# A change to a kernel

A Trainium2 kernel in raw Bass. Each change is traced through the code before it is run; then its result is given, and at the end why.

## The inputs

From the reference program:

~~~python
D_MODEL = 1024
BATCH = 1
SEQ = 256
DEPTH = 2
HEAD_DIM = 64
N_HEADS = D_MODEL // HEAD_DIM
N_HEADS_A = N_HEADS // 4
N_HEADS_B = N_HEADS // 4
N_HEADS_C = N_HEADS - N_HEADS_A - N_HEADS_B
WIDTH_A = N_HEADS_A * HEAD_DIM
WIDTH_B = N_HEADS_B * HEAD_DIM
WIDTH_C = N_HEADS_C * HEAD_DIM
DIFF_DIM = HEAD_DIM // 2
ROPE_THETA = 500000.0
ROPE_FRACTION = 4
Q_BLOCK = 128
MOBA_BLOCK = 256
MOBA_TOPK = 3
MOBA_Q_CHUNK = 32
DILATED_PATTERNS = ((128, 1), (512, 4), (2048, 16))
SW_BLOCK = 128
D_FF = ((8 * D_MODEL // 3 + 255) // 256) * 256
CONV_WIDTH = 3
EPS = 1e-6
NEG_INF = -1e30
DEPTH_2 = 1
SSM_WIDTH = D_MODEL // 2
SSM_GROUP = 16
SSM_GROUPS = SSM_WIDTH // SSM_GROUP
SSM_STATE = 64
DT_MIN = 1e-3
DT_MAX = 1e-1
ATTN_HEADS = 8
ATTN_KV_HEADS = 2
ATTN_WIDTH = ATTN_HEADS * HEAD_DIM
IDX_HEADS = 8
IDX_DIM = 32
TOPK_MAX = 256
ROPE_THETA_2 = 10000.0
NEG_BIG = -1e30
PEER_HEADS = 8
PEER_KEYS = 128
PEER_EXPERTS = PEER_KEYS * PEER_KEYS
PEER_KEY_DIM = 128
PEER_TOPK = 16
def setup_inputs(seed=0):
    out = dict(first_inputs(seed))
    for name, value in second_inputs(seed + 1).items():
        if name != "x":
            out[name + "_2"] = value
    return out
def setup_inputs(seed=0):
    import zlib
    import numpy as np
    out = dict(_drawn_inputs(seed))
    spreads = {}
    factors = {'a_re_2': 200.0,
     'norm_f_g_2': 22.961,
     'a_im_2': 32.4,
     'log_dt_2': 34.992,
     'b_re_2': 35.432,
     'b_im_2': 35.992,
     'c_re_2': 38.952,
     'c_im_2': 38.976}
    for name, (base, spread) in spreads.items():
        noise = np.random.default_rng([zlib.crc32(name.encode()), seed]).standard_normal(out[name].shape)
        drawn = base * np.exp(spread * noise) if base else spread * noise
        out[name] = __import__('jax').numpy.asarray(drawn.astype(out[name].dtype))
    for name, factor in factors.items():
        out[name] = (out[name] * factor).astype(out[name].dtype)
    return out
~~~

## The kernel

This version passes the check below. Parts that the changes do not touch are left out, as marked.

~~~python
import math
from contextlib import ExitStack
import numpy as np
import concourse.bass as bass
from concourse import mybir
F32 = mybir.dt.float32
F32R = mybir.dt.float32r
I32 = mybir.dt.int32
U32 = mybir.dt.uint32
BF16 = mybir.dt.bfloat16
ALU = mybir.AluOpType
ACTF = mybir.ActivationFunctionType
# ... lines 13 to 25 left out
K_ID, K_IOTA, K_MC, K_MD, K_CA, K_SA, K_CI, K_SI, K_INV, K_T = 0, 128, 256, 768, 1280, 1344, 1408, 1440, 1472, 1484
# ... lines 27 to 38 left out
    def up(self, *events):
        self.n += self.step
        for ev in events:
            self.values[ev] = self.n
        return self.sem
class Engine:
    def __init__(self, e, counting):
        self.e, self.counting, self.met = e, counting, {}
    def wait_ge(self, signal, *events):
        if not events:
            value = signal.n
        elif self.counting:
            value = 0
        else:
            value = max(signal.values[ev] for ev in events)
        if value > self.met.get(signal.name, 0):
            self.met[signal.name] = value
            self.e.wait_ge(signal.sem, value)
class Count:
    def then_inc(self, sem, n):
        return self
# ... lines 60 to 68 left out
def program(nc, x_d, pos_d, consts_d, smalls_d, win_d, wout_d, wup_d, wdown_d, rows_d, wu_d, wqkv_d, wqk_d, wga_d, wsm_d,
            wglu_d, wsu_d, wau_d, wout2_d, wpq_d, keys_d, ut_d, vt_d, out_d, spill_d):
    with ExitStack() as ctx:
# ... lines 72 to 75 left out
        ids = scoped(ctx, "ids", 128)
# ... lines 77 to 79 left out
        hw, sel_s = scoped(ctx, "hw", 2304), scoped(ctx, "sel_s", 2304)
# ... lines 81 to 85 left out
        con_s = scoped(early, "con", 1664)
# ... lines 87 to 105 left out
        proj = scoped(sc_2, "proj", 2128)[:, :].rearrange("p (t n) -> p t n", t=2)
# ... lines 107 to 109 left out
        BT = scoped(sc_2, "BT", 1024)[:, :].rearrange("p (j i s) -> p j i s", j=2, i=4)
        cw = scoped(sc_2, "cw", 1024)[:, :]
        gy = scoped(sc_2, "gy", 1024)[:, :].rearrange("p (i t) -> p i t", i=4)
# ... lines 113 to 121 left out
        banks = [ctx.enter_context(nc.psum_tensor(f"bank{i}", [128, 512], F32)) for i in range(8)]
        def signal(name, step=1):
            return Signal(ctx.enter_context(nc.semaphore(name)), name, step)
        pe_out, act_out, dve_out, pool_out = [signal(n) for n in ("pe_out", "act_out", "dve_out", "pool_out")]
# ... lines 126 to 166 left out
        held, halves_of, before, halved = [], [], {}, {}
# ... lines 168 to 183 left out
        for i in range(n_units):
            if i < 6:
                lower.append("pd"[i % 2])
            elif first["ut"] <= i < first["ut"] + J_GATE:
                lower.append("p")
            elif first["ut"] <= i < first["vt"]:
                lower.append("d")
            elif i in (first["win", 1] + 1, first["win", 1] + 3):
                lower.append("d")
            elif any(u <= i < u + 4 for u in normed):
                lower.append("p")
            elif i >= first["ut"]:
                lower.append("dp"[i % 2])
            elif i >= first["wpq"]:
                lower.append("dp"[i % 2])
            elif i in (first["wout2"] + 5, first["wout2"] + 7):
                lower.append("d")
            elif i >= first["wglu"]:
                lower.append("p")
            else:
# ... lines 204 to 206 left out
                elif first["wdown", L] <= i < first["wdown", L] + 6:
                    lower.append("p")
                elif first["wdown", L] + 6 <= i < first["wdown", L] + NTILE:
# ... lines 210 to 238 left out
        def con(c, n):
            return con_s[:, c - 128:c - 128 + n]
# ... lines 241 to 247 left out
        iota = con(K_IOTA, 128)
        maskC = con(K_MC, 512).rearrange("p (t k) -> p t k", t=2)
        maskD = con(K_MD, 512).rearrange("p (t k) -> p t k", t=2)
# ... lines 251 to 261 left out
        dt_, xr, th, rr, fr = [stat(16) for _ in range(5)]
        sn, cn, sh, e1, kr, ki = [stat(16) for _ in range(6)]
        t16 = [stat(16) for _ in range(4)]
        lam = [stat(1) for _ in range(DEPTH)]
# ... lines 266 to 268 left out
        rlam = [stat(4) for _ in range(2)]
# ... lines 270 to 291 left out
                    o = 64 * (h % 2)
                    maps1.append((t + 1, qkT[o:o + 64, 4 * g + h // 2, tcols(t)], qkT[o:o + 64, 4 * g + 2 + h // 2, 0:128 * t + 128],
                                  [qkv[:, k, 768 * g + 512 + 64 * h:768 * g + 576 + 64 * h] for k in range(2)],
                                  (maskC if g == CAUSAL else maskD)[:, t, 0:128 * t + 128], 0.125, out_bank[g][t], 256 * t + 64 * h, g))
        N_ATT = len(maps1)
        OPENING, L_EXPS = (0, 8, 10, 12, 13), (9, 11)
        STATES = (9, 10, 11)
        def held_by(maps, i):
            while i >= NB:
                i -= NB
                if maps[i]:
                    return i
            return None
        def score_bank(i):
            return i % 2 if i < 32 else 3 * (i % 2)
        def turn_bank(c):
            return 2 + c // 2 % 2 if c < 32 else 2
        def pair_of(maps, c):
            return [i for i in (c, c + 1) if 0 <= i < len(maps) and maps[i]]
        def turned_pair(maps, buf, c):
            n = 128 * maps[c][0]
            return [a.rearrange("p (i k) -> p i k", i=2)[:, :, 0:n] for a in
                    (buf[:, 2048 + 256 * (c % NB):2560 + 256 * (c % NB)], banks[turn_bank(c)][:, :])]
        att2 = tab_s[:, 0:3072]
        kk_s, ki_s = tab_s[:, 4096:4608], tab_s[:, 4608:4864]
        rel = [sel_s[:, 0:1024].rearrange("p (h s) -> p h s", h=8), tab_s[:, 0:2048].rearrange("p (h s) -> p h s", h=8)]
        sc = [sel_s[:, 1024 + 256 * t:1280 + 256 * t] for t in range(2)]
        mask2 = [sel_s[:, 1536 + 256 * t:1792 + 256 * t] for t in range(2)]
        ya = tab_s[:, 3072:4096].rearrange("p (t n) -> p t n", t=2)
        ropeQ_tmp = [gates[:, 0, 1024:1664], gates[:, 1, 1024:1664], tab_s[:, 0:640], tab_s[:, 4096:4736]]
# ... lines 322 to 331 stand in the diff
        Br = [ssb[:, 1024 + 512 * j:1536 + 512 * j].rearrange("p (n c) -> p n c", n=16) for j in range(2)]
        tmpb = ssb[:, 2048:2560].rearrange("p (n c) -> p n c", n=16)
        Cr, nCi = cw[:, 0:512], cw[:, 512:1024]
        nCr = gy[:, 2:4, :].rearrange("p i t -> p (i t)")
        prod, *turned_z = [a.rearrange("p (a b t) -> p a b t", a=2, b=2) for a in (ssb[:, 0:1024], ssb[:, 1024:2048], ssv[:, 512:1536])]
        w_in, z = [a.rearrange("p (a t) -> p a t", a=2) for a in (ssb[:, 2048:2560], ssv[:, 0:512])]
        dsk = sml(S_DSK, 4)
        kk2 = kk_s.rearrange("p (t h r d) -> p t h r d", t=2, h=2, r=2)
        ki4 = ki_s.rearrange("p (t r d) -> p t r d", t=2, r=4)
        srcs2 = [proj[:, :, 128 * j:128 * j + 128] for j in range(4)]
        srcs2 += [kk_s.rearrange("p (t c) -> p t c", t=2)[:, :, 128 * j:128 * j + 128] for j in range(2)]
        srcs2 += [proj[:, :, 768 + 128 * j:896 + 128 * j] for j in range(2)]
        srcs2 += [ki_s.rearrange("p (t c) -> p t c", t=2)]
        maps2 = []
        for t in range(2):
            for h in range(8):
                o = 64 * (h % 2)
                maps2.append((t + 1, qT2[o:o + 64, h // 2, tcols(t)], qT2[o:o + 64, 4 + h // 4, 0:128 * t + 128],
                              [proj[:, k, 640 + 64 * (h // 4):704 + 64 * (h // 4)] for k in range(2)],
                              mask2[t][:, 0:128 * t + 128], 0.125, 4 + t, 64 * h, t))
        H = H_s[:, :].rearrange("p (j t) -> p j t", j=128)
        R_AT = 16896
        assert R_AT >= 1664 + 896 + 8192 + 6144
        r_at = [R_AT]
        def RT(n):
            r_at[0] += n
            assert r_at[0] <= 32768
            return H_s[:, r_at[0] - n:r_at[0]]
        pqT = RT(4096).rearrange("p (n t) -> p n t", n=16)
        S = RT(4096).rearrange("p (t n c) -> p t n c", t=2, n=16)
# ... lines 362 to 370 left out
        sel = RT(256).rearrange("p (a n) -> p a n", a=2)
# ... lines 372 to 385 left out
        bank_of = {}
        def ps(*item):
            return banks[bank_of[item]][:, :]
# ... lines 389 to 401 left out
        def sp(q):
            q.e.dma_start(x[:, 1, :], x_d[:, 1, :]).then_inc(x1_in.up("x"), 16)
            for i in range(n_units):
# ... lines 405 to 407 left out
                elif j is not None:
# ... lines 409 to 415 left out
        def pe(p):
            emptied = [None] * 8
            turn = [0]
            def rot(of=range(8)):
                turn[0] += 1
                return list(of)[turn[0] % len(of)]
            def claim(b):
                if emptied[b]:
                    p.wait_ge(emptied[b][0], *emptied[b][1:])
# ... lines 425 to 441 left out
            def turned(st, src, ncol, ts, after, of=range(8)):
                for t in ts:
                    for k0, n in parts(st, 0, ncol // 4):
                        b = rot(of)
                        claim(b)
                        p.wait_ge(*after(t, k0 // 4))
                        for k in range(n):
                            m = p.e.transpose(banks[b][:, k * 128:k * 128 + 128], src[:, t, (k0 + k) * 128:(k0 + k + 1) * 128], ids[:, :])
                        m.then_inc(pe_out.up(("T", st, t, k0)), 1)
                        bank_of["T", st, t, k0] = b
                        emptied[b] = (dve_out, ("hT", st, t, k0))
            def turned_whole(st, src, ts):
                for t in ts:
                    for q in range(2):
                        b = rot()
                        claim(b)
                        p.wait_ge(dve_out, ("nrm", st, t))
                        for k in range(4):
                            m = p.e.transpose(banks[b][:, k * 128:k * 128 + 128], src[:, t, (4 * q + k) * 128:(4 * q + k + 1) * 128], ids[:, :])
                        m.then_inc(pe_out.up(("T", st, t, q)), 1)
                        bank_of["T", st, t, q] = b
                        emptied[b] = (dve_out if q else act_out, ("hT", st, t, q))
            def by_tokens(tag, units, n_slabs, cw, nu, kper, off, ready, empties, of=range(8), skew=(), between=None, at=(0, 1), whole=hTw):
                for n in range(n_slabs):
                    bs = [rot(of), rot(of)]
# ... lines 467 to 469 left out
                    for h, t in order:
# ... lines 471 to 475 left out
                        if h == 0:
                            claim(b)
# ... lines 478 to 486 left out
                        if h == nu - 1:
                            bank_of[tag, n, t] = b
                            emptied[b] = empties(n, t)
                            m.then_inc(pe_out.up(("mm", tag, n, t), ("used", i) if t else None), 1)
                        elif t:
# ... lines 492 to 494 left out
            def by_features(tag, u0, n_slabs, kt, c2, off, ready, empties):
                for n in range(n_slabs):
                    i = u0 + n
                    unit(i)
                    for c in range(c2):
                        b = rot()
                        claim(b)
# ... lines 502 to 508 left out
                        bank_of[tag, c2 * n + c] = b
                        emptied[b] = empties(c2 * n + c)
                        m.then_inc(pe_out.up(("mm", tag, c2 * n + c), ("used", i) if c == c2 - 1 else None), 1)
            def run(gen):
                for _ in gen:
                    pass
# ... lines 515 to 524 left out
            def scores(tag, maps, c, ready):
                pair = pair_of(maps, c)
                for i in pair:
                    claim(score_bank(i))
                    ready(i)
                for i in pair:
# ... lines 531 to 533 left out
                    emptied[b] = (dve_out, ("msk", tag, i))
            def weights_turned(tag, maps, buf, c):
                for i in pair_of(maps, c):
                    b = turn_bank(c)
                    if i == c:
                        claim(b)
                    p.wait_ge(act_out, ("ex", tag, i))
                    for k in range(maps[i][0]):
                        o = 1024 + 256 * (i % NB) + 128 * k
                        m = p.e.transpose(banks[b][:, 256 * (i % 2) + 128 * k:256 * (i % 2) + 128 * k + 128], buf[:, o:o + 128], ids[:, :])
                    if i > c:
                        m.then_inc(pe_out.up(("eT", tag, c)), 1)
                        emptied[b] = (act_out if c // 2 % 2 else dve_out, ("eTc", tag, c))
            def weighted(tag, maps, buf, c, ready=None):
                for i in pair_of(maps, c):
# ... lines 549 to 552 left out
                    if oc == 0:
                        claim(ob)
                    mm(banks[ob][:, oc:oc + 64], [(buf[:, 2048 + 256 * (i % NB) + 128 * k:2176 + 256 * (i % NB) + 128 * k], v[k]) for k in range(nk)]
                       ).then_inc(pe_out.up(("pv", tag, i)), 1)
            def kept_streaming(n, b):
                claim(b)
                for k in range(n):
                    p.e.transpose(banks[b][:, 128 * (k % 4):128 * (k % 4) + 128], ids[:, :], ids[:, :])
            p.wait_ge(id_in, "id")
            turned(("n", 0), mix, 8, (0, 1), lambda t, q: (dve_out, ("nrm", ("n", 0), t, q)))
            for L in range(DEPTH):
# ... lines 564 to 571 left out
                def qk_turned(js, of=(0, 1)):
                    for j in js:
                        b = rot(of)
                        claim(b)
                        p.wait_ge(pool_out if j // 4 else dve_out, ("rope", L, j // 4))
                        for s in range(2):
                            for t in range(2):
                                m = p.e.transpose(banks[b][:, s * 256 + t * 128:s * 256 + t * 128 + 128], qkv[:, t, qk_cols[j + s]:qk_cols[j + s] + 128], ids[:, :])
                        m.then_inc(pe_out.up(("qkT", L, j)), 1)
                        bank_of["qkT", L, j] = b
                        emptied[b] = (act_out if j // 2 % 2 else dve_out, ("qkT", L, j))
                def out_turned(g, of):
                    b = rot(of)
                    claim(b)
                    p.wait_ge(dve_out, ("mix", L, g))
                    for k in range(2):
                        for t in range(2):
                            m = p.e.transpose(banks[b][:, k * 256 + t * 128:k * 256 + t * 128 + 128], mix[:, t, 256 * g + 128 * k:256 * g + 128 * k + 128], ids[:, :])
                    m.then_inc(pe_out.up(("mT", L, g)), 1)
                    bank_of["mT", L, g] = b
                    emptied[b] = (dve_out, ("mT", L, g))
                def att_steps_of(c):
# ... lines 594 to 597 left out
                    if i in (7, 15):
                        emptied[maps1[i][6]] = (dve_out, ("mix", L, DIFF, i // 8, "ps"))
                    if i in (23, 31, 43):
                        emptied[maps1[i][6]] = (dve_out, ("mix", L, maps1[i][8]))
                def out_unit(j, halves, between=()):
                    n, h = WOUT[j]
                    i = first["wout", L] + j
                    for t in halves:
# ... lines 606 to 608 left out
                        if h == 0:
                            claim(b)
                        m = mm3(banks[b][:, :], [hT(("n",), 2 * h + k, tcols(t)) for k in range(2)], [unit_pair(i, k, 2, slice(0, 512)) for k in range(2)], h == 0, h == 3,
                                lambda k: p.wait_ge(dve_out, ("mT", L, h)))
                        if h == 3:
                            bank_of[("wout", L), n, t] = b
                            emptied[b] = (dve_out, ("xa", L, t, n))
                            m.then_inc(pe_out.up(("mm", ("wout", L), n, t), ("used", i) if t else None), 1)
                        elif t:
# ... lines 618 to 625 left out
                for k in range(24):
                    next(slabs)
# ... lines 628 to 656 left out
                for f in range(NTILE):
                    b = rot()
                    claim(b)
# ... lines 660 to 665 left out
                    bank_of["up", L, f] = b
                    emptied[b] = (dve_out, ("conv", L, f, 1))
                acc = [[rot() for _ in range(2)] for _ in range(2)]
                for f, t in down_order:
                    i = first["wdown", L] + f
                    if t == 0:
                        unit(i)
                    for n in range(2):
                        b = acc[t][n]
                        if f == 0:
                            claim(b)
                        p.wait_ge(pool_out, ("y", L, f))
                        m = mm3(banks[b][:, :], [(yTh[:, f, tcols(t)], yTl[:, f, tcols(t)])], [unit_pair(i, 0, 1, slice(n * 512, (n + 1) * 512))],
                                f == 0, f == NTILE - 1)
                        if f == NTILE - 1:
                            bank_of["down", L, t, n] = b
                            emptied[b] = (dve_out, ("xd", L, t, n))
                            m.then_inc(pe_out.up(("down", L, t, n), ("used", i) if t and n else None), 1)
                        elif t and n:
                            m.then_inc(pe_out.up(("used", i)), 1)
                if L == 0:
                    turned(("n", 1), mix, 8, (0,), lambda t, q: (dve_out, ("nrm", ("n", 1), t, q)), of=[b for b in range(8) if b not in acc[1]])
            turned_whole(("n", 2), hn2, (0, ))
            kept_streaming(30, rot())
            turned_whole(("n", 2), hn2, (1, ))
            def input_unit(c, of):
                i, b = of_kind["u"][c], rot(of)
                unit(i)
                claim(b)
                for k in range(8):
                    whole_at(("n", 2), 0, k // 4)
                    whole_at(("n", 2), 1, k // 4)
                    m = p.e.matmul(banks[b][:, 0:256], unit_whole(i, k, 8, tcols(0)), hTw[:, k, ALLC], start=k == 0, stop=k == 7)
# ... lines 699 to 714 stand in the diff
                yield from by_tokens("wga", of_kind["g"], 3, 512, 4, 2, 0, ready_whole(("n", 2)), lambda n, t: (act_out, ("ev", "wga", n, t)), of=low)
                yield from by_tokens("wga3", of_kind["g"][12:], 1, 512, 4, 2, 0, ready_whole(("n", 2)), lambda n, t: (act_out, ("ev", "wga", 3, t)), of=(5, 6))
            fill = {"q": by_tokens("wqkv", of_kind["q"], 2, 512, 4, 2, 0, ready_whole(("n", 2)), lambda n, t: (act_out, ("ev", "wqkv", n, t)), of=low),
                    "k": by_tokens("wqk", of_kind["k"], 1, 40, 1, 8, 0, ready_whole(("n", 2)), lambda n, t: (act_out, ("ev", "wqk", n, t)), of=low),
                    "g": gates_projected()}
            def state_in(m):
                pair = (2 * m, 2 * m + 1)
                for n in pair:
                    claim(4 + n % 2)
                p.wait_ge(dve_out, ("BT", 0))
                p.wait_ge(act_out, ("BT", 1), ("ev", "u", m // 2))
                for j in range(2):
                    for n in pair:
                        b, o = 4 + n % 2, 32 * (n % 4)
                        s = mm(banks[b][:, 256 * j:256 * j + 256], [(BT[o:o + 32, j, n // 4, :], uT[o:o + 32, n // 4, :])])
                        if j == 1:
                            s.then_inc(pe_out.up(("bu", n)), 1)
                            bank_of["bu", n] = b
                            emptied[b] = (dve_out, ("prod", n))
            def state_out(m):
                pair = (2 * m, 2 * m + 1)
                yb = 6 + m // 2 % 2
                if m % 2 == 0:
                    claim(yb)
                p.wait_ge(dve_out, "nCi")
                p.wait_ge(pool_out, ("prod", 2 * m + 1))
                for j, (l, a, b) in enumerate(((Cr, 0, 0), (nCr, 1, 1), (nCi, 0, 1), (nCi, 1, 0))):
                    for n in pair:
                        o = 32 * (n % 4)
                        s = p.e.matmul(banks[yb][o:o + 32, 0:256], l[:, 32 * n:32 * n + 32], turned_z[n % 2][:, a, b, :], start=j == 0, stop=j == 3, tile_position=(0, o))
                        if j == 3:
                            s.then_inc(pe_out.up(("ys", n)), 1)
                bank_of["ys", m // 2] = yb
                emptied[yb] = (dve_out, ("gy", m // 2))
            def queries_turned(j):
                b = rot(side)
                claim(b)
                if j < 4:
                    p.wait_ge(dve_out, "ropeQ")
                elif j == 4:
                    p.wait_ge(act_out, "dupK")
                elif j == 6:
                    p.wait_ge(pool_out, "ropeI")
                else:
                    p.wait_ge(act_out, "dupI")
                ns = min(2, 9 - j)
                for s in range(ns):
                    for t in range(2):
                        m = p.e.transpose(banks[b][:, s * 256 + t * 128:s * 256 + t * 128 + 128], srcs2[j + s][:, t, :], ids[:, :])
                m.then_inc(pe_out.up(("qT2", j)), 1)
                bank_of["qT2", j] = b
                emptied[b] = (act_out, ("qT2", j))
            def index_scores(i):
                pair = (i, i + 1)
                at = [rot(side), rot(side)]
                for b in at:
                    claim(b)
                p.wait_ge(act_out, ("qT2", 6), ("qT2", 8))
                for s in range(2):
                    for i, b in zip(pair, at):
                        t, h = idx_of[i]
                        nk, o = 128 * t + 128, 32 * h
                        m = mm(banks[b][:, nk * s:nk * s + nk], [(qT2[o:o + 32, 6 + s, tcols(t)], qT2[o:o + 32, 8, 0:nk])])
                        if s:
# ... lines 779 to 787 stand in the diff
                        next(fill[kind])
                    for j in Q_TURNS.get((m, f), ()):
                        queries_turned(j)
                    if (m, f) in IDX:
                        index_scores(IDX[m, f])
                if m < 7:
                    state_in(m + 1)
                    state_out(m)
            next(fill["g"])
            next(fill["g"])
            state_out(7)
            def glu(n):
                i, b = first["wglu"] + n, 7 - n
                unit(i)
                claim(b)
                p.wait_ge(act_out, "gelu")
                for c in range(2):
                    m = mm(banks[b][:, 256 * c:256 * c + 256], [(unit_whole(i, k, 4, tcols(c)), gy[:, k, :]) for k in range(4)])
                m.then_inc(pe_out.up(("used", i), ("glu", n)), 1)
                emptied[b] = (dve_out, ("glu", n))
            up = by_tokens("wsu", range(first["wsu"], n_units), 2, 512, 2, 2, 0, lambda t, k: p.wait_ge(dve_out, ("glu", k // 2)), lambda n, t: (dve_out, ("gs", n, t)), of=(6, 7), whole=gt2)
            def attention_up(t, n):
                b = 2 * t + n
                for h in range(2):
                    i = first["wau"] + 2 * n + h
                    if t == 0:
                        unit(i)
                    if h == 0:
                        claim(b)
                    p.wait_ge(act_out, ("hT", "ya", t))
                    for k in range(2):
                        m = p.e.matmul(banks[b][:, :], hTw[:, 2 * h + k, tcols(t)], unit_whole(i, k, 2, slice(0, 512)), start=h + k == 0, stop=h + k == 2)
                    if h == 1:
                        bank_of["wau", n, t] = b
                        emptied[b] = (dve_out, ("ga", n, t))
                        m.then_inc(pe_out.up(("mm", "wau", n, t), ("used", i) if t else None), 1)
                    elif t:
# ... lines 825 to 827 left out
            def ya_turned(t):
                b = 4 + t
                claim(b)
                p.wait_ge(dve_out, ("ya", t))
                for k in range(4):
                    m = p.e.transpose(banks[b][:, k * 128:k * 128 + 128], ya[:, t, k * 128:k * 128 + 128], ids[:, :])
                m.then_inc(pe_out.up(("T", "ya", t)), 1)
                emptied[b] = (act_out, ("hT", "ya", t))
            def me_turned(t):
                turned("me", gates, 8, (t, ), lambda t, q: (dve_out, ("me", 1, t)), of=range(8) if t else (0, 1, 6, 7, 0, 1, 6, 7))
            for c in range(0, 20, 2):
                scores("d", maps2, c, sel_ready)
                weights_turned("d", maps2, att2, c - 2)
                weighted("d", maps2, att2, c - 4)
                if c in (10, 18):
                    emptied[4 + c // 18] = (dve_out, ("ya", c // 18))
                if c in C_GATES:
                    next(fill["g"])
                if c == C_GLU:
                    run(fill["g"])
                    glu(0)
                    glu(1)
                if c in C_WSU:
                    next(up)
# ... lines 852 to 862 left out
            spare = rot()
# ... lines 864 to 868 left out
            for t in range(2):
                for n in range(0, 16, 4):
                    b = rot()
                    claim(b)
# ... lines 873 to 879 left out
                    bank_of["S", t, n] = b
                    emptied[b] = (act_out if n // 4 % 2 else dve_out, ("S", t, n))
            def hidden(j):
                i, b = first["ut"] + j, hid_bank(j)
                unit(i)
                claim(b)
                m = mm3(banks[b][:, 0:256], [unit_pair(i, k, 8, tcols(0)) for k in range(8)], [hT(("f", 2), k, ALLC) for k in range(8)], True, True, ready_both(("f", 2)))
                m.then_inc(pe_out.up(("used", i), ("hid", j)), 1)
                emptied[b] = (dve_out, ("HG", j)) if gated_before(j) else (act_out, ("H", j))
            def sel_turned(t):
                b = 2 + t
                claim(b)
                p.wait_ge(dve_out, ("picked", t))
                for j, src in enumerate((gt.rearrange("p h k -> p (h k)"), sel[:, 0, :], sel[:, 1, :])):
                    m = p.e.transpose(banks[b][:, j * 128:(j + 1) * 128], src, ids[:, :])
                m.then_inc(pe_out.up(("sel", t)), 1)
                emptied[b] = (dve_out, ("selG", t))
            def gates_of(g):
                b = gate_bank(g)
                claim(b)
# ... lines 900 to 905 left out
                emptied[b] = (dve_out, ("G", g))
            def down(js):
                for t in range(2):
                    for j in js:
# ... lines 910 to 913 left out
                        for n in range(2):
                            b = 4 + 2 * t + n
                            if j == 0:
                                claim(b)
# ... lines 918 to 921 left out
                            elif n and j == 127:
# ... lines 923 to 941 left out
        def act(a):
# ... lines 943 to 987 left out
            def weights_copied(tag, maps, buf, c):
                if pair_of(maps, c) and c // 2 % 2:
                    a.wait_ge(pe_out, ("eT", tag, c))
                    do(*turned_pair(maps, buf, c), ACTF.Copy, ("eTc", tag, c))
            load(x[:, 0, :], x_d[:, 0, :], x0_in, "x")
            load(ids[:, :], consts_d[:, 0:128], id_in, "id")
# ... lines 994 to 997 left out
            load(con_s[:, 0:K_W - 128], consts_d[:, 128:K_W], con_in, "con")
# ... lines 999 to 1003 left out
            for L in range(DEPTH):
# ... lines 1005 to 1012 left out
                def att_step(c):
                    for i in pair_of(maps1, c):
                        exps(("a", L), maps1, att, i)
                    weights_copied(("a", L), maps1, att, c - 2)
# ... lines 1017 to 1087 left out
                        do(cb[f % 4][half], ps("up", L, f)[:, 256 * half:256 * half + 256], ACTF.Identity, ("c", L, f, half), scale=col[:, 2:3], bias=col[:, 3:4])
# ... lines 1089 to 1094 left out
                for f, t in down_order:
# ... lines 1096 to 1099 left out
                    elif f == NTILE - 1:
# ... lines 1101 to 1119 left out
            a.wait_ge(pe_out, ("BT", 1))
            do(BT[:, 1], quad(ps("BT", 1)), ACTF.Copy, ("BT", 1))
            a.wait_ge(dve_out, ("phase", 1))
            do(tab_half[1], tab_half[1], ACTF.Sin, ("tab", 1), scale=SIN_SCALE)
            def queries():
                for n in range(2):
                    for h in range(4):
                        if h == 3:
                            for t in range(2):
                                a.wait_ge(pe_out, ("mm", "wqkv", n, t))
                                do(proj[:, t, n * 512:(n + 1) * 512], ps("wqkv", n, t), ACTF.Copy, ("ev", "wqkv", n, t))
                        yield
            def index_queries():
                for t in range(2):
                    a.wait_ge(pe_out, ("mm", "wqk", 0, t))
                    do(proj[:, t, 1024:1064], ps("wqk", 0, t)[:, 0:40], ACTF.Copy, ("ev", "wqk", 0, t))
# ... lines 1136 to 1143 left out
                                do(gates[:, t, n * 512:(n + 1) * 512], ps(*tag), ACTF.Sigmoid if n < 3 else ACTF.Copy, ("ev", "wga", n, t))
# ... lines 1145 to 1154 left out
            fill = {"q": queries(), "k": index_queries(), "g": gates_projected()}
            for m, f in [(m, f) for m in range(8) for f in range(len(FILL[m]))]:
                if (m, f) == (N_ROPE + 1, 1):
                    a.wait_ge(pool_out, "ropeI")
                    for t in range(2):
                        do(ki4[:, t], proj[:, t, 1024:1056].unsqueeze(1).broadcast_to([128, 4, 32]), ACTF.Copy, "dupI")
                    a.wait_ge(dve_out, "ropeQ")
                    a.wait_ge(pool_out, "ropeK")
                    for t in range(2):
                        kv = proj[:, t, 512:640].rearrange("p (h d) -> p h d", h=2)
# ... lines 1165 to 1168 left out
                else:
                    next(fill[FILL[m][f]])
                for j in Q_TURNS.get((m, f), ()):
# ... lines 1172 to 1175 left out
            a.wait_ge(dve_out, ("gy", 3))
            do(gy, gy, ACTF.Gelu_apprx_tanh, "gelu")
# ... lines 1178 to 1180 left out
            for c in range(0, 20, 2):
                if c == C_GLU:
                    for _ in fill["g"]:
                        pass
                for i in pair_of(maps2, c):
                    exps("d", maps2, att2, i)
                weights_copied("d", maps2, att2, c - 2)
                if c == C_GLU:
# ... lines 1189 to 1191 left out
                    for n in range(2):
                        a.wait_ge(pe_out, ("glu", n))
                        do(banks[7 - n][:, :], banks[7 - n][:, :], ACTF.Sigmoid, ("glu", n))
# ... lines 1195 to 1217 left out
                    do(S[:, t, n:n + 4, :], quad(ps("S", t, n)), ACTF.Copy, ("S", t, n))
# ... lines 1219 to 1266 left out
        def dve(v):
# ... lines 1268 to 1277 left out
            def tt(out, a, b, op, ev=None, alone=False):
                if not alone:
                    v.wait_ge(dve_out)
                v.e.tensor_tensor(out, a, b, op).then_inc(dve_out.up(ev), 1)
# ... lines 1282 to 1332 left out
            def opening():
                v.wait_ge(pos_in, "pos")
                v.wait_ge(con_in, "con")
                copy(posf, pos_i)
                a3 = ang.rearrange("p (t f) -> p t f", t=2)
                tt(a3, posf.unsqueeze(2).broadcast_to([128, 2, 12]), con(K_INV, 12).unsqueeze(1).broadcast_to([128, 2, 12]), ALU.mult)
# ... lines 1339 to 1402 left out
            def phase_tables(L):
                tv, ptmp = con(K_T, 256), headtmp.rearrange("p (n t) -> p n t", n=2)
# ... lines 1405 to 1415 left out
            def rope(u, half, cos, sin, tmp, ev):
                n = 2 * u.shape[2] * half
                per = tmp[0].shape[1] // n
                ts4 = [tmp[i // per][:, i % per * n:(i % per + 1) * n].rearrange("p (t u f) -> p t u f", t=2, u=u.shape[2]) for i in range(4)]
                x1, x2 = u[:, :, :, 0:half], u[:, :, :, half:2 * half]
                cb_ = cos.unsqueeze(2).broadcast_to([128, 2, u.shape[2], half])
                sb_ = sin.unsqueeze(2).broadcast_to([128, 2, u.shape[2], half])
                tt(ts4[0], x1, cb_, ALU.mult)
                tt(ts4[1], x2, sb_, ALU.mult, alone=True)
                tt(ts4[2], x2, cb_, ALU.mult, alone=True)
                tt(ts4[3], x1, sb_, ALU.mult, alone=True)
                tt(x1, ts4[0], ts4[1], ALU.subtract)
                tt(x2, ts4[2], ts4[3], ALU.add, ev)
            def masked(tag, maps, buf, i):
                nk, mask, scale, b = maps[i][0], maps[i][4], maps[i][5], score_bank(i)
                v.wait_ge(pe_out, ("sc", tag, i))
                if held_by(maps, i) is not None:
                    v.wait_ge(act_out, ("ex", tag, held_by(maps, i)))
                v.e.tensor_tensor_reduce(buf[:, 256 * (i % NB):256 * (i % NB) + 128 * nk], banks[b][:, 0:128 * nk], mask, -scale, 3e38, ALU.add, ALU.min,
                                         mx[:, i:i + 1]).then_inc(dve_out.up(("msk", tag, i)), 1)
            def weights_copied(tag, maps, buf, c):
                if pair_of(maps, c) and c // 2 % 2 == 0:
                    v.wait_ge(pe_out, ("eT", tag, c))
                    copy(*turned_pair(maps, buf, c), ("eTc", tag, c), alone=True)
# ... lines 1440 to 1470 left out
            for L in range(DEPTH):
# ... lines 1472 to 1502 left out
                def att_step(c):
                    for i in pair_of(maps1, c):
                        masked(("a", L), maps1, att, i)
                    weights_copied(("a", L), maps1, att, c - 2)
# ... lines 1507 to 1509 left out
                    for _ in range(2):
                        for g in later:
                            next(g, None)
# ... lines 1513 to 1524 left out
                for k in range(24):
# ... lines 1526 to 1529 left out
                    elif k == 0 or k % 4 == 3 and k > 3:
                        v.wait_ge(pe_out, ("mm", ("win", L), k // 4, 0))
                        copy(qkv[:, 0, k // 4 * 512:k // 4 * 512 + 512], ps(("win", L), k // 4, 0), ("ev", "win", L, k // 4, 0), alone=True)
                    if L == 0 and k in OPENING:
                        next(opening_, None)
                    qk_turned(QK_TURNS.get(k, ()))
                    stream(first["win", L] + k)
                    if L == 0 and k in STATES:
                        next(constants_, None)
                    if k == 3:
                        v.wait_ge(act_out, "cosP", ("ev", "win", L, 0, 1))
                        rope(view[DIFF], 4, cosp[:, :, 0:4], sinp[:, :, 0:4], spare, ("rope", L, DIFF))
# ... lines 1542 to 1576 left out
                for f in range(NTILE):
# ... lines 1578 to 1581 left out
                        bank = ps("up", L, f)[:, 256 * half:256 * half + 256]
# ... lines 1583 to 1585 left out
                    if L == 0 and f >= 2:
                        next(constants_, None)
                tables = phase_tables(L)
                for f, t in down_order:
                    if f >= 3:
                        next(tables, None)
# ... lines 1592 to 1629 left out
            tt(Br[0], Bb[0], krb, ALU.mult)
            tt(tmpb, Bb[1], kib, ALU.mult)
            tt(Br[0], Br[0], tmpb, ALU.subtract)
            tt(Br[1], Bb[1], krb, ALU.mult)
            tt(tmpb, Bb[0], kib, ALU.mult)
            tt(Br[1], Br[1], tmpb, ALU.add, "Br")
# ... lines 1636 to 1638 left out
            v.wait_ge(pe_out, ("BT", 0))
            copy(BT[:, 0], quad(ps("BT", 0)), ("BT", 0), alone=True)
            def skipped(n):
                i = n // 4
                v.wait_ge(pe_out, ("ys", n))
                stt(gy[:, i, :], uT[:, i, :], dsk[:, i:i + 1], ps("ys", i)[:, 0:256], ALU.mult, ALU.add, ("gy", i))
            def chosen():
                for t in range(2):
                    s_, m_ = sc[t][:, 0:128 * t + 128], mask2[t][:, 0:128 * t + 128]
                    for h in range(8):
                        r, wcol = rel[t][:, h, :], proj[:, t, 1056 + h:1057 + h]
# ... lines 1650 to 1655 left out
                            yield
                    stt(s_, s_, 0.0625, maskC[:, t, 0:128 * t + 128], ALU.mult, ALU.add)
                    for r in range(8):
                        v.wait_ge(dve_out)
                        v.e.max(m8, s_).then_inc(dve_out.up(), 1)
                        v.wait_ge(dve_out)
                        v.e.match_replace(s_, m8, s_, TAKEN).then_inc(dve_out.up(), 1)
                        yield
                    ts(m_, s_, -2e38, NEG, ALU.is_gt, ALU.mult)
                    tt(m_, m_, maskC[:, t, 0:128 * t + 128], ALU.add, ("sel", t))
            choice = chosen()
            def product(n):
                cs = tab_s[:, :].rearrange("p (a n t) -> p a n t", a=2, n=16)[:, :, n, :]
                csb = cs.unsqueeze(1).broadcast_to([128, 2, 2, 256])
                bv = ps("bu", n)[:, :].rearrange("p (a t) -> p a t", a=2)
                v.wait_ge(pe_out, ("bu", n))
                v.wait_ge(act_out, ("tab", n // 8))
                tt(prod, bv.unsqueeze(2).broadcast_to([128, 2, 2, 256]), csb, ALU.mult, ("prod", n))
            def products_summed(n):
                v.wait_ge(dve_out)
                tt(w_in[:, 0, :], prod[:, 0, 0, :], prod[:, 1, 1, :], ALU.add, ("w", n, 0), alone=True)
                tt(w_in[:, 1, :], prod[:, 1, 0, :], prod[:, 0, 1, :], ALU.subtract, ("w", n, 1), alone=True)
            def scanned(n):
                if n:
                    v.wait_ge(pool_out, ("prod", n - 1))
                for j in range(2):
                    v.wait_ge(dve_out, ("w", n, j))
                    v.e.tensor_tensor_scan(z[:, j, :], rr[:, n:n + 1].broadcast_to([128, 256]), w_in[:, j, :], 0.0, ALU.mult, ALU.add
                                           ).then_inc(dve_out.up(("z", n)), 1)
            product(0)
# ... lines 1686 to 1702 stand in the diff
            def gated_slab(tag, which, n, t):
                sl = gates[:, t, which * 1024 + n * 512:which * 1024 + (n + 1) * 512]
                v.wait_ge(pe_out, ("mm", tag, n, t))
                tt(sl, ps(tag, n, t)[:, :], sl, ALU.mult, ("ga" if which else "gs", n, t))
                if which:
                    s0 = gates[:, t, n * 512:(n + 1) * 512]
                    tt(s0, s0, sl, ALU.add, ("me", n, t))
            v.wait_ge(act_out, "gelu")
            for c in range(0, 20, 2):
# ... lines 1712 to 1726 stand in the diff
                if c in (10, 18):
                    t = c // 18
                    r = rden[:, 8 * t:8 * t + 8]
                    v.wait_ge(act_out, ("ex", "d", 8 * t + 7))
                    reciprocal(r, den[:, 8 * t:8 * t + 8])
                    v.wait_ge(pe_out, ("pv", "d", 8 * t + 7))
                    tt(ya[:, t, :].rearrange("p (h d) -> p h d", h=8), banks[4 + t][:, :].rearrange("p (h d) -> p h d", h=8),
                       r.unsqueeze(2).broadcast_to([128, 8, 64]), ALU.mult, ("ya", t))
                if c == C_WAU:
                    gated_slab("wau", 1, 0, 0)
            gated_slab("wau", 1, 1, 0)
            gated_slab("wau", 1, 0, 1)
            turned("me", (0, ), 2)
            gated_slab("wau", 1, 1, 1)
            turned("me", (1, ), 2)
            to_norm(("f", 2), "wout2", first["wout2"], first["row", "f", 2], gates[:, :, 1024:2048], ("xa", 2))
            for c in range(16):
                if c % 2 == 0:
                    v.wait_ge(pe_out, ("mm", "pq", c))
                    copy(pqT[:, c, :], ps("pq", c)[:, 0:256], ("ev", "pq", c), alone=True)
                stream(first["wpq"] + c)
            for t in range(2):
                for n in (0, 8):
                    v.wait_ge(pe_out, ("S", t, n))
                    copy(S[:, t, n:n + 4, :], quad(ps("S", t, n)), ("S", t, n), alone=True)
            stream(first["keys"])
            stream(first["keys"] + 1)
            def top16(values, index, s_, ev=None):
                v.wait_ge(dve_out)
                v.e.max(values[:, 0:8], s_).then_inc(dve_out.up(), 1)
# ... lines 1757 to 1764 left out
            def routing(t):
# ... lines 1766 to 1775 left out
                if t:
                    v.wait_ge(pe_out, ("sel", t - 1))
# ... lines 1778 to 1786 left out
                for c, pp in ((0, pa), (1, pb)):
# ... lines 1788 to 1791 left out
                    reduce_sum(sel[:, c, :].rearrange("p (h k) -> p h k", h=8), oh)
# ... lines 1793 to 1797 left out
            def sel_turned(t):
                bank = banks[2 + t]
                v.wait_ge(pe_out, ("sel", t))
# ... lines 1801 to 1824 left out
            for j in range(128):
                if j in J_SEL:
                    for _ in steps:
                        pass
# ... lines 1829 to 1831 left out
                next(steps, None)
                if j % 5 == 4:
                    next(steps, None)
# ... lines 1835 to 1870 left out
        def pool(g):
# ... lines 1872 to 1879 left out
            def tt(out, a, b, op, ev=None, alone=False):
                if not alone:
                    g.wait_ge(pool_out)
                g.e.tensor_tensor(out, a, b, op).then_inc(pool_out.up(ev), 1)
# ... lines 1884 to 1896 left out
            def rope(u, half, cos, sin, tmp, ev):
                n = 2 * u.shape[2] * half
                per = tmp[0].shape[1] // n
                ts4 = [tmp[i // per][:, i % per * n:(i % per + 1) * n].rearrange("p (t u f) -> p t u f", t=2, u=u.shape[2]) for i in range(4)]
                x1, x2 = u[:, :, :, 0:half], u[:, :, :, half:2 * half]
                cb_ = cos.unsqueeze(2).broadcast_to([128, 2, u.shape[2], half])
                sb_ = sin.unsqueeze(2).broadcast_to([128, 2, u.shape[2], half])
                tt(ts4[0], x1, cb_, ALU.mult)
                tt(ts4[1], x2, sb_, ALU.mult)
                tt(ts4[2], x2, cb_, ALU.mult)
                tt(ts4[3], x1, sb_, ALU.mult)
                tt(x1, ts4[0], ts4[1], ALU.subtract)
                tt(x2, ts4[2], ts4[3], ALU.add, ev)
# ... lines 1910 to 1914 left out
            for L in range(DEPTH):
# ... lines 1916 to 1921 left out
                for k in range(24):
                    if k < 23:
                        stream(first["win", L] + k)
                    if k in ROPES and ROPES[k] != DIFF:
                        g.wait_ge(dve_out, ("ev", "win", L, k // 4, 0), ("rope", L, DIFF))
                        g.wait_ge(act_out, "cosP", ("ev", "win", L, k // 4, 1))
                        rope(view[ROPES[k]], 8, cosp[:, :, 4:12], sinp[:, :, 4:12], spare, ("rope", L, ROPES[k]))
# ... lines 1929 to 1965 left out
            for n in range(16):
# ... lines 1967 to 1973 left out
                if n == 2 * N_ROPE + 1:
                    cosI = con(K_CI, 32).rearrange("p (t f) -> p t f", t=2)
                    sinI = con(K_SI, 32).rearrange("p (t f) -> p t f", t=2)
                    g.wait_ge(act_out, ("ev", "wqk", 0, 1))
                    rope(proj[:, :, 768:1056].rearrange("p t (u d) -> p t u d", d=32), 16, cosI, sinI, ropeI_tmp, "ropeI")
                    cosA = con(K_CA, 64).rearrange("p (t f) -> p t f", t=2)
                    sinA = con(K_SA, 64).rearrange("p (t f) -> p t f", t=2)
                    g.wait_ge(act_out, ("ev", "wqkv", 1, 1))
                    rope(proj[:, :, 512:640].rearrange("p t (u d) -> p t u d", d=64), 32, cosA, sinA, ropeK_tmp, "ropeK")
# ... lines 1983 to 2009 left out
        def _(e):
            sp(Engine(e, False))
        @block.scalar
        def _(e):
            act(Engine(e, False))
        @block.vector
        def _(e):
            dve(Engine(e, False))
        @block.tensor
        def _(e):
            pe(Engine(e, False))
        @block.gpsimd
        def _(e):
            pool(Engine(e, False))
def constants():
# ... lines 2025 to 2029 left out
    for t in range(2):
# ... lines 2031 to 2036 left out
        for dim, kc, ks in ((64, K_CA, K_SA), (32, K_CI, K_SI)):
# ... lines 2038 to 2042 left out
    for rot, o in ((8, 0), (16, 4)):
        h = rot // 2
        c[:, K_INV + o:K_INV + o + h] = np.power(np.float32(500000.0), -np.arange(h, dtype=np.float32) * 2.0 / rot)
# ... lines 2046 to 2052 left out
def layout(i):
# ... lines 2054 to 2076 left out
    up = np.asarray(i["w_up"]).reshape(DEPTH, 8, 128, 2, NTILE, 128)
# ... lines 2078 to 2083 left out
    a["wqkv"] = slabs(w2[:, 512:1536], 512)
# ... lines 2085 to 2108 left out
_ORDER = ["x", "pos", "consts", "smalls", "win", "wout", "wup", "wdown", "rows", "wu", "wqkv", "wqk", "wga", "wsm", "wglu", "wsu",
# ... lines 2110 to 2125 left out
~~~

## The check

Each version is built for the chip and then run in the instruction-level simulator with its race detector on. The run must end, and the outputs must be finite and agree with the reference within bounds. A version can fail by a data race, a semaphore race, a deadlock, NaN or inf, wrong values, a read of memory that it has not written, or a refusal by the build. The simulator fills memory that was never written with NaN and refuses most reads of bytes that still belong to an earlier tile.

## Change 1, to the kernel above

~~~diff
--- before.py
+++ after.py
@@ -322,10 +322,10 @@
         ropeI_tmp = [gates[:, 0, 1664:1952], gates[:, 1, 1664:1952], tab_s[:, 640:928], tab_s[:, 4736:5024]]
         ropeK_tmp = [gates[:, 0, 1536:1664], gates[:, 1, 1536:1664], tab_s[:, 928:1056], tab_s[:, 5024:5152]]
         N_ROPE, N_REL = 2, 7
-        Q_TURNS = {(3, 1): (8, 6), (3, 2): (0, 2), (4, 0): (4, )}
+        Q_TURNS = {(3, 1): (8, 6), (3, 2): (0, 2), (5, 2): (4, )}
         idx_of = [(t, h) for t in range(2) for h in range(4)]
         IDX = {(4, 0): 0, (4, 1): 2, (5, 0): 4, (5, 1): 6}
-        CHOICE = {8: 2, 9: 4, 10: 3, 11: 3, 12: 3, 13: 3, 14: 3, 15: 3}
+        CHOICE = {9: 4, 10: 3, 11: 3, 12: 1, 13: 3, 14: 3, 15: 3}
         C_GATES, C_GLU, C_WSU, C_WAU = (0, 2), 4, (6, 8, 12, 14), 16
         gt2 = ssb[:, 0:1024].rearrange("p (c t) -> p c t", c=4)
         Bb = [ssb[:, 512 * j:512 * j + 512].rearrange("p (n c) -> p n c", n=16) for j in range(2)]
@@ -699,16 +699,18 @@
                 m.then_inc(pe_out.up(("mm", "u", c), ("used", i)), 1)
                 bank_of["u", c] = b
                 emptied[b] = (act_out, ("ev", "u", c))
+            def b_turned():
+                for j in range(2):
+                    b = 6 + j
+                    claim(b)
+                    p.wait_ge(dve_out, "Br")
+                    for i in range(4):
+                        m = p.e.transpose(banks[b][:, i * 128:(i + 1) * 128], Br[j][:, 4 * i:4 * i + 4, :].rearrange("p n c -> p (n c)"), ids[:, :])
+                    m.then_inc(pe_out.up(("BT", j)), 1)
+                    bank_of["BT", j] = b
+                    emptied[b] = (act_out if j else dve_out, ("BT", j))
             input_unit(0, range(8))
-            for j in range(2):
-                b = rot()
-                claim(b)
-                p.wait_ge(dve_out, "Br")
-                for i in range(4):
-                    m = p.e.transpose(banks[b][:, i * 128:(i + 1) * 128], Br[j][:, 4 * i:4 * i + 4, :].rearrange("p n c -> p (n c)"), ids[:, :])
-                m.then_inc(pe_out.up(("BT", j)), 1)
-                bank_of["BT", j] = b
-                emptied[b] = (act_out if j else dve_out, ("BT", j))
+            turn[0] += 2
             low, side = [0, 1, 2, 3], (2, 3)
             def gates_projected():
                 low[:] = [0, 1]
@@ -779,9 +781,13 @@
                             m.then_inc(pe_out.up(("idx", i)), 1)
                             bank_of["idx", i] = b
                             emptied[b] = (act_out, ("rel", i))
+            next(fill["q"])
+            b_turned()
             state_in(0)
             for m in range(8):
                 for f, kind in enumerate(FILL[m]):
+                    if (m, f) == (0, 0):
+                        continue
                     if kind == "u":
                         input_unit((m + 1) // 2, low if m < 2 else side)
                     else:
@@ -1686,17 +1692,17 @@
             for n in range(16):
                 products_summed(n)
                 scanned(n)
+                if n == 2 * N_ROPE + 1:
+                    cosA = con(K_CA, 64).rearrange("p (t f) -> p t f", t=2)
+                    sinA = con(K_SA, 64).rearrange("p (t f) -> p t f", t=2)
+                    v.wait_ge(act_out, ("ev", "wqkv", 1, 1))
+                    rope(proj[:, :, 0:512].rearrange("p t (u d) -> p t u d", d=64), 32, cosA, sinA, [w[:, 0:512] for w in ropeQ_tmp], "ropeQ")
                 if n < 15:
                     product(n + 1)
                 if n < 2:
                     ts(x[:, n, :], mix[:, n, :], rstg[:, n:n + 1], None, ALU.mult, None)
                 if n % 4 == 1 and n > 1:
                     skipped(n - 2)
-                if n == 2 * N_ROPE + 1:
-                    cosA = con(K_CA, 64).rearrange("p (t f) -> p t f", t=2)
-                    sinA = con(K_SA, 64).rearrange("p (t f) -> p t f", t=2)
-                    v.wait_ge(act_out, ("ev", "wqkv", 1, 1))
-                    rope(proj[:, :, 0:512].rearrange("p t (u d) -> p t u d", d=64), 32, cosA, sinA, [w[:, 0:512] for w in ropeQ_tmp], "ropeQ")
                 for _ in range(CHOICE.get(n, 0)):
                     next(choice)
             skipped(15)
@@ -1712,15 +1718,15 @@
                 if c == 8:
                     for _ in choice:
                         pass
+                if c == C_GLU + 2:
+                    for n in range(2):
+                        v.wait_ge(act_out, ("glu", n))
+                        tt(gt2[:, 2 * n:2 * n + 2, :], gy[:, 2 * n:2 * n + 2, :], banks[7 - n][:, :].rearrange("p (c t) -> p c t", c=2), ALU.mult, ("glu", n))
                 for i in pair_of(maps2, c):
                     masked("d", maps2, att2, i)
                 weights_copied("d", maps2, att2, c - 2)
                 if c < 8:
                     next(choice, None)
-                if c == C_GLU + 2:
-                    for n in range(2):
-                        v.wait_ge(act_out, ("glu", n))
-                        tt(gt2[:, 2 * n:2 * n + 2, :], gy[:, 2 * n:2 * n + 2, :], banks[7 - n][:, :].rearrange("p (c t) -> p c t", c=2), ALU.mult, ("glu", n))
                 if c in (C_WSU[1] + 2, C_WSU[3] + 2):
                     for t in range(2):
                         gated_slab("wsu", 0, (c - C_WSU[1]) // 6, t)
~~~

### Trace

1. Hunks in order.
- Q_TURNS: turn 4 moves from (4,0) to (5,2). CHOICE: step 8 dropped, 12 goes from 3 to 1.
- PE: the B transposes become `b_turned()` on fixed banks 6 and 7; `turn[0] += 2` replaces their two `rot()` calls.
- PE: `next(fill["q"])`, then `b_turned()`, ahead of `state_in(0)`; (0,0) is skipped in the loop.
- DVE: the query rope at n = 5 runs before `product(6)` instead of after `skipped(3)`. Buffers: `proj`, `ropeQ_tmp` in `gates` and `tab_s`.
- DVE: the `gt2` products at c = 6 run before `masked`. Banks 7 and 6, `gy`, `ssb[:, 0:1024]`.

2. Does the bank rotation shift for the q slab? Before: one rot for `input_unit`, two for BT, two for q. After: one, plus 2, then two. The q slab gets the same banks. `low` is still `[0, 1, 2, 3]`, because `low[:] = [0, 1]` runs only when the gates generator first steps. `input_unit(..., low if m < 2 else side)` meets the same turn values up to m = 3, so there it cannot land on an in-flight q bank that it missed before.

3. Claims of banks 6 and 7. Among the earlier holders is one of the `turned_whole` copies, and possibly `input_unit(0, range(8))`. `input_unit` already waited through `whole_at` for all of hT, so those copies are done. If u0 sits in bank 6 or 7, `claim` waits for `("ev", "u", 0)`, which deadlocks only if ACT evacuates u0 after its `a.wait_ge(pe_out, ("BT", 1))`. The ACT lines just before that are left out. What is visible after it runs straight to the Sin of the table and the fill generators, and u0 is not a fill item: the loop's index `(m + 1) // 2` would repeat unit 0 only at m = 0. So u0 before BT is the likely order, though unseen.

4. After BT, who uses 6 and 7? `state_out(0)` claims 6, with `emptied[6] = (dve_out, ("BT", 0))`. `state_out(2)` claims 7, with `(act_out, ("BT", 1))`. `state_in(0)` also waits for both BT events. Both copies occur early on engines that wait for nothing later, so no bank conflict arises.

5. Can the first q step hang before BT? It is a `by_tokens` step on whole weights (`unit_whole`, `hTw`). Its unit is the next q unit, and no weight unit moves across it, since BT uses none. ACT reaches its q evacuation only at h == 3, after BT, and PE's first q step does not wait for that. DVE needs nothing from q before `("BT", 0)`. The skip at (0,0) assumes FILL[0][0] is "q"; the FILL table is left out. ACT still consumes its own (0,0) step, so the orders agree if it is.

6. Lifetime of Br. `Br` lies in ssb 1024 to 2048, reused as `turned_z[0]`. Its first write there follows z 0, which follows `product(0)`, which waits for `("bu", 0)`. That matmul comes after the transposes in PE order, and the Trainium skill's TensorE page states that MATMULs start and complete in program order. The later BT changes nothing here.

7. Rope at n = 5 before `product(6)`: a cycle? It waits for `("ev", "wqkv", 1, 1)`. Products 0 to 5 and scan 5 are already issued. PE's `state_in(3)` at the end of m = 2 claims banks whose events are prod 4 and 5: met. `state_out(2)` needs Pool's prod 5, which follows z 5: met. PE can therefore walk the m = 3 fills. Prod 6 and 7 are first needed by `state_in(4)`, after those fills. ACT waits for "ropeQ" at (3,1), so q was already evacuated before that. `skipped(3)`, now after the rope, feeds `("gy", 0)`, first claimed by `state_out(4)`. No cycle.

8. Rope scratch bytes. `tab_s[:, 0:512]` and `tab_s[:, 4096:4608]` are the tables for n = 0 and 1. `product(6)` reads 1536:1792 and 5632:5888, disjoint. Pool's last use of tables 0 and 1 is closed by `v.wait_ge(pool_out, ("prod", n - 1))` in `scanned(5)`, that is prod 4. `gates` 1024:1536 is disjoint from ropeK's 1536:1664 and ropeI's 1664:1952. The gates slab written there later follows ACT's ropeQ wait.

9. Turn 4 at (5,2). Both PE and ACT index the same Q_TURNS by (m, f), so they agree. It takes effect only if FILL[5] has three entries; otherwise `("qT2", 4)` is never produced. About 8 q, 1 k, 3 u and roughly 12 g items over eight m values make three each, and (3,2) is already used. The source `kk_s` (4096:4608) has no other writer between dupK and (5,2): att2 ends at 3072 and ya at 4096. The shifted rots on `side` are all claimed, and index pairs still take two consecutive rots, hence both banks. Total rots before the (5,6) slab are unchanged.

10. CHOICE arithmetic. Old total: 2 + 4 + 18 = 24. New: 4+3+3+1+3+3+3 = 20, with four more at c = 0, 2, 4, 6 and the rest drained at c = 8. `sel_ready` for t = 1 first matters at scores c = 8, and DVE drains `choice` before `masked(8)`.
Question: `rel[1]` is `tab_s[:, 0:2048]`, inside `att2`. If heads of t = 1 remain unread when c = 0 starts, masked and exps overwrite them. With a yield for every head, the heads would end at next number 24, and 20 would leave four unread.

11. The printed `yield` in the head loop is one level deeper than `r, wcol = ...`, so it is conditional (condition left out). With k head yields per t, the old unguarded 24 nexts require 2k + 16 >= 24, so k >= 4. The t = 1 heads end by next 2k + 8. For k = 4, one yield per pair, that is 16, below 20. The old table fits this too: 12 nexts through n = 11 for t = 0 and exactly 24 in all, then `next(choice, None)` finishing. k of 5 or 6 is also safe; 7 would race. The pair reading fits the index pairs, though its line is unseen.

12. Choice timing. At n = 9 the t = 0 heads need rel 0 to 3, from (4,0) and (4,1), before `state_in(5)`, which needs only prod 8 and 9. Under k = 4, the t = 1 heads start at n = 13, when rel 4 to 7 from m = 5 do not depend on DVE's later products. `("sel", 0)` comes in that same step, ahead of the attention loop.

13. `gt2` at c = 6 before `masked(6)`. It waits for act `("glu", n)`, which ACT issues at c = 4 after exps 4 and 5 (masked at DVE's c = 4). PE's `glu` at c = 4 follows `weighted(0)`, needing eTc 0, copied by DVE at c = 2. Nothing there waits for msk 6 or eTc 4. `ssb[:, 0:1024]` is `prod`, last read by DVE's own `products_summed(15)`. Each `tensor_tensor` has a single PSUM input, within the Trainium skill's PSUM limit of one for VectorE. This closes.

14. Weighing: no printed line makes a cycle, conflict or stale read. The riskiest access is `chosen()` reading `rel[1]` against att2 writes; the deeper `yield` with 20 nexts covers all t = 1 heads under the pair reading. Unseen remain that condition, ACT's u0 order and FILL. The forecast is a pass, with a data race at rel[1] as the main alternative.

Verdict before the run: it passes the check (chance of passing: 79 in 100).

### Result

The version failed with a data race.

~~~text
RaceCondition: Single-core race (core 0)
READ(sel_s) without proper synchronization with prior op WRITE(sel_s) which is DVE instruction #999, but this READ is only synchronized with DVE instructions through #998.
Prior Instruction I-5785 : DVE TensorTensor wait:S[dve_out]>=782 out=[dt.float32@sel_s_set+1792:[[2304, 128], [1, 256]]] in=[dt.float32@sel_s_set+1792:[[2304, 128], [1, 256]], dt.float32@con_set+384:[[1664, 128], [1, 256]]] op=AluOpType.add  update:S[dve_out]++1
Current Instruction I-5787 : DVE TENSOR_TENSOR_REDUCE_ADD_MIN wait:S[pe_out]>=572 out=[dt.float32@tab_set:[[8192, 128], [1, 256]], dt.float32@sta_set+532:[[768, 128], [1, 1]]] in=[dt.float32@bank0_set:[[512, 128], [1, 256]], dt.float32@sel_s_set+1792:[[2304, 128], [1, 256]], 300000000000000000000000000000000000000, -0.125] isa_opcode=174 verify=True op_name=TENSOR_TENSOR_REDUCE_ADD_MIN rd1_en=True subdim=0 shape=CustomDveShape.TTSS imm2=0.0 row=1 perf_max=0 stateful=False 
~~~

## Trying a fix

The prior instruction, DVE #999, waits for `dve_out` >= 782 and writes `sel_s` 1792:2048, that is `mask2[1]`: the final `tt(m_, m_, ..., ("sel", t))` of `chosen()`. The current one, `masked` of map 8, reads those bytes; its `pe_out` >= 572 reaches DVE only through #998. Program order on DVE does not cover the read.

With likely four head yields per t, the generator ends at next 25. The old table's 24 put it at c = 0, after which `gt2` waited on `dve_out`. The new `CHOICE` gives 20; c = 0 to 6 bring 24, so the drain at c = 8 issues the write directly before `masked`.

A repair can wait for `("sel", 1)` after the drain. Doing it there keeps the new schedule; all later maps read the same mask. `("sel", 0)` is followed by full waits.

~~~diff
--- before.py
+++ after.py
@@ -1719,4 +1719,5 @@
                     for _ in choice:
                         pass
+                    v.wait_ge(dve_out, ("sel", 1))
                 if c == C_GLU + 2:
                     for n in range(2):
~~~

The drain has issued the write of `("sel", 1)` before the new wait, so the wait names an increment already queued on DVE: it cannot deadlock, and it orders #999 before `masked` of maps 8 to 19. No bytes, banks or counts change. The risk left is a second fault behind this one, in the moved `gt2` products or the later slabs; the run had already passed DVE's c = 6, which makes that unlikely. Chance of passing: 90 in 100.

The patched version passed the check.

The run confirms that the added wait cures the fault; the patched version was not run on a chip. The change is kept whole. The four head yields were a guess at left-out lines: five fit the passing kernel too, with the end at next 27, c = 4. The forecast's "maps 8 to 19" is false: `maps2` holds 16 maps, so 8 to 15. The try also lays the cover through #998 to `pe_out` >= 572. The message does not, and the wait for `dve_out` >= 782 on #999, ahead of the read on the same queue, already gives that cover.

## Why change 1 failed

Issue order on one VectorE queue does not order a read after a write; a completion wait or an explicit drain must. Before the change the generator ended by c = 4, and the first `tt` of `gt2` at c = 6 waited for all of `dve_out`. That `tt` covers the mask on either side of the c = 6 `next`, so the cut in `CHOICE` alone set the fault off.

A chip could be harmed, though this pair of ops is not among those measured: the Trainium skill's VectorE page measures stale reads between consecutive DVE ops without a semaphore, and the code prints no DVE op between these two.

The trace in hindsight. Step 10 went wrong: "DVE drains `choice` before `masked(8)`" was taken as making the mask ready. That is issue order only, and `masked` has no `v.wait_ge(dve_out...)`. The step's mention of `sel_ready`, whose lines are left out, does not help either: had PE waited there for `("sel", 1)`, the wait for `pe_out` >= 572 would have covered #999.

Step 11 had the numbers: 24 yields for k = 4, with the old extra `next(choice, None)` finishing the generator. It never set the new 20 + 4 = 24 against them. Step 14's closing claim of no stale read fell with this.

The rel[1] race that step 14 ranked as the main alternative was not reported. The patched version keeps the same 20 nexts and passed, so the simulator does not bear that suspicion out.

To carry over. When a change moves a write past a wait, here by altering how many generator steps run, recount where each moved write is issued and check that its first reader, on the same queue too, still comes after a completion wait or an explicit drain covering it.
